# A change to a kernel

A Trainium2 kernel in raw Bass. Each change is traced through the code before it is run; then its result is given, and at the end why.

## The inputs

From the reference program:

~~~python
D_MODEL = 1024
BATCH = 1
SEQ = 512
DEPTH = 2
CHUNK = 64
N_MIXERS = 2
N_CONV_LAYERS = (DEPTH + 1) // 2
N_SSD_LAYERS = DEPTH // 2
N_MOD = 6
EPS = 1e-6
SC_WIDTH = 3
M_EXPAND = 2
M_D_INNER = M_EXPAND * D_MODEL
M_HEAD_DIM = 64
M_N_HEADS = M_D_INNER // M_HEAD_DIM
M_N_GROUPS = 8
M_HEADS_PER_GROUP = M_N_HEADS // M_N_GROUPS
M_D_STATE = 128
M_CONV_WIDTH = 4
M_CONV_DIM = M_D_INNER + 2 * M_N_GROUPS * M_D_STATE
M_IN_DIM = M_D_INNER + M_CONV_DIM + M_N_HEADS
SSD_CHUNK = CHUNK
D_FF = -(-8 * D_MODEL // (3 * 256)) * 256
DEPTH_2 = 1
ATTN_HEAD_DIM = 64
ATTN_WIDTH = D_MODEL // 2
ATTN_HEADS = ATTN_WIDTH // ATTN_HEAD_DIM
LEFT_CHUNKS = 8
BAND = (LEFT_CHUNKS + 1) * CHUNK
REL_CLIP = 128
N_REL = 2 * REL_CLIP + 1
DN_HEAD_DIM = 128
DN_WIDTH = D_MODEL - ATTN_WIDTH
DN_HEADS = DN_WIDTH // DN_HEAD_DIM
CONV_WIDTH = 4
MIX_WIDTH = ATTN_WIDTH + DN_WIDTH
IN_PROJ_WIDTH = 3 * ATTN_WIDTH + 4 * DN_WIDTH + 2 * DN_HEADS
PEER_HEADS = 8
PEER_KEY_DIM = 256
N_KEYS = 128
def setup_inputs(seed=0):
    out = dict(first_inputs(seed))
    for name, value in second_inputs(seed + 1).items():
        if name != "x":
            out[name + "_2"] = value
    return out
def setup_inputs(seed=0):
    import zlib
    import numpy as np
    out = dict(_drawn_inputs(seed))
    spreads = {}
    factors = {'m_conv_b': 5.794,
     'm_d': 3.007,
     'm_norm_g': 21.043,
     'norm1_gain_2': 8.0,
     'attn_q_gain_2': 8.0,
     'attn_k_gain_2': 8.0,
     'attn_out_gain_2': 64.0,
     'dn_a_log_2': 3.987,
     'dn_dt_bias_2': 3.005,
     'dn_out_gain_2': 22.99,
     'norm2_gain_2': 42.302,
     'peer_query_gain_2': 41.256,
     'attn_rel_bias_2': 5.626}
    for name, (base, spread) in spreads.items():
        noise = np.random.default_rng([zlib.crc32(name.encode()), seed]).standard_normal(out[name].shape)
        drawn = base * np.exp(spread * noise) if base else spread * noise
        out[name] = jnp.asarray(drawn.astype(out[name].dtype))
    for name, factor in factors.items():
        out[name] = (out[name] * factor).astype(out[name].dtype)
    return out
~~~

## The kernel

This version passes the check below. Parts that the changes do not touch are left out, as marked.

~~~python
from contextlib import ExitStack
import concourse.bass as bass
from concourse import mybir
ALU = mybir.AluOpType
ACT = mybir.ActivationFunctionType
F32 = mybir.dt.float32
F32R = mybir.dt.float32r
U32 = mybir.dt.uint32
AX_X = mybir.AxisListType.X
D = 1024
S = 512
FF = 2816
# ... lines 13 to 40 left out
    def at(self, key):
        return self.sem, self.value.get(key, 0)
# ... lines 43 to 52 left out
    def at(self, key):
        return self.value.get(key, (self.sems[0], 0))
# ... lines 55 to 90 left out
    def done(self, key):
        b, n = self.where.get(key, (0, -1))
        return self.sems[b], n + 1
# ... lines 94 to 99 left out
    def wait_ge(self, sem, value):
        if value > self.known.get(sem.name, 0):
            self.known[sem.name] = value
            if self.e is not None:
                self.e.wait_ge(sem, value)
# ... lines 105 to 161 left out
def build(nc, t, out):
    ctx = ExitStack()
    with ctx:
# ... lines 165 to 176 left out
        at = [0]
# ... lines 178 to 205 left out
        rst = [take(512) for _ in range(2)]
# ... lines 207 to 220 left out
        ps = Psum([psum[:, i, :] for i in range(8)], [new_sem(f"bank{i}_free") for i in range(8)], book)
# ... lines 222 to 226 left out
        PIECES, pc = [], {}
# ... lines 228 to 235 left out
        for kk in range(8):
# ... lines 237 to 248 left out
        for kk in range(16):
# ... lines 250 to 308 left out
        def act_ahead(e):
            p = nxt["act"]
            if p >= NSPLIT:
                return
            nxt["act"] += 1
            i, n = w_tile(p)
            e.wait_ge(*w_in.at(("w", p)))
            if p >= 3:
                e.wait_ge(*gemm.at(p - 3))
            e.act(w_r[:, i:i + n], raw[slot_of(NUMBER["w", p])][:, 0:n], ACT.Copy).then_inc(*w_hi.tick(p))
        def dve_ahead(e):
            while nxt["dve"] < len(LOADS):
                a = nxt["dve"]
                nxt["dve"] += 1
                kind, p = LOADS[a]
                if kind == "ada":
                    dve_ada(e, p, raw_first[slot_of(a)])
                    continue
                if p >= NSPLIT:
                    return
                i, n = w_tile(p)
                e.wait_ge(*w_hi.at(p))
                e.tt(w_r[:, i + 1024:i + 1024 + n], raw[slot_of(a)][:, 0:n], w_f[:, i:i + n],
                     ALU.subtract).then_inc(*w_lo.tick(p))
                return
# ... lines 334 to 376 left out
        def pe_after(e, p, banks):
            for j in FIN.get(p, ()):
                pe_fin(e, j, banks)
        def dve_after(e, p):
            for j in FIN.get(p, ()):
                dve_fin(e, j)
# ... lines 383 to 419 left out
        def act_rstd(e, name, last, n, r, width=512):
            e.wait_ge(*sq.done(last))
            e.act(r, ps[name][:, 0:width], ACT.Ln, bias=cc("eps"), scale=1.0 / n).then_inc(*ps.release(name))
            e.wait_ge(*ps.done(name))
            e.act(r, r, ACT.Exp, scale=-0.5).then_inc(*rs_ok.tick(name))
# ... lines 425 to 429 left out
        def act_pre(e, i):
            if i:
                act_ahead(e)
# ... lines 433 to 435 left out
            act_rstd(e, ("pre", i), ("pre", i, 7), D, rst[0])
# ... lines 437 to 440 left out
        def dve_pre(e, i):
            if i:
                dve_ahead(e)
            for k in range(10):
                if k < 8:
# ... lines 446 to 451 left out
                    e.stt(h_b(k), xT[:, k, :], pre(i, k), rst[0], ALU.mult, ALU.mult).then_inc(
# ... lines 453 to 459 left out
        def pe_first(e, i, keys):
# ... lines 461 to 468 left out
            for key in keys:
                pe_after(e, pc[key], ALL)
        def pe_out(e, i, groups, rhs, ready, norm=True, behind_first=None):
# ... lines 472 to 474 left out
            for kk in range(8):
                o = ps.claim(("y", i, kk), SEVEN)
                e.wait_ge(*ps.vacant(("y", i, kk)))
                for k0, nk in groups:
                    p = pc["out", i, kk, k0]
                    pe_gemm(e, p, o, rhs, k0, k0 == 0, k0 == groups[-1][0], ready if kk == 0 else None)
                    pe_after(e, p, SEVEN)
# ... lines 482 to 487 left out
        def act_out(e, i, groups):
            for kk in range(8):
                for k0, nk in groups:
                    act_ahead(e)
# ... lines 492 to 498 left out
            act_rstd(e, ("post", i), ("post", i, 7), D, rst[1])
# ... lines 500 to 503 left out
        def dve_out(e, i, groups):
            dve_derived_post(e, i)
            for kk in range(8):
                for k0, nk in groups:
                    dve_ahead(e)
                    dve_after(e, pc["out", i, kk, k0])
            e.wait_ge(*rs_ok.at(("post", i)))
            for k in range(9):
                if k < 8:
                    e.wait_ge(*ps.done(("y", i, k)))
                    e.tt(yT[:, k, :], yT[:, k, :], rst[1], ALU.mult).then_inc(*y_sc.tick((i, k)))
# ... lines 515 to 524 left out
        at[0] = BASE
# ... lines 526 to 530 left out
        def pe_conv(e):
            for kk in range(8):
                if kk == 0:
                    pe_first(e, 0, [("conv", 0, 0), ("conv", 0, 1)])
                for part in range(0 if kk else 2, 3):
# ... lines 536 to 539 left out
                    pe_after(e, p, ALL)
        def act_conv(e):
            for kk in range(8):
                v = cv[kk % 3]
                act_ahead(e)
# ... lines 545 to 548 left out
                act_ahead(e)
# ... lines 550 to 553 left out
                act_ahead(e)
                e.wait_ge(*ps.done(("conv", kk, 2)))
                e.act(u_r[:, kk, :], u, ACT.Copy).then_inc(*u_hi.tick(kk))
        def dve_conv(e):
            for kk in range(8):
                v, u = cv[kk % 3], ga["cu", kk]
                dve_ahead(e)
                dve_after(e, pc["conv", kk, 0])
                dve_ahead(e)
# ... lines 563 to 565 left out
                dve_after(e, pc["conv", kk, 1])
# ... lines 567 to 570 left out
                dve_ahead(e)
# ... lines 572 to 574 left out
                dve_after(e, pc["conv", kk, 2])
                e.wait_ge(*u_hi.at(kk))
                e.tt(ul_r[:, kk, :], u, u_f[:, kk, :], ALU.subtract).then_inc(*ga.release(("cu", kk)))
        at[0] = BASE
# ... lines 579 to 581 left out
        def pe_ffn(e, half):
            pe_first(e, half, [("ffn", half, 0, 0), ("ffn", half, 0, 1), ("ffn", half, 1, 0)])
            for kk in range(1, KF):
                for part in range(1 if kk == 1 else 0, 2):
# ... lines 586 to 589 left out
                    pe_after(e, pc[key], ALL)
        def act_ffn(e, half):
            for kk in range(KF):
                gate, up, use = ("ffn", half, kk, 0), ("ffn", half, kk, 1), ("fg", half, kk)
                if kk:
                    act_ahead(e)
# ... lines 596 to 599 left out
                act_ahead(e)
                e.wait_ge(*ps.done(up))
                e.act(a_r[:, kk, :], g, ACT.Copy).then_inc(*f_hi.tick((half, kk)))
        def dve_ffn(e, half):
            for kk in range(KF):
                gate, up, use = ("ffn", half, kk, 0), ("ffn", half, kk, 1), ("fg", half, kk)
                g = ga[use]
                if kk:
                    dve_ahead(e)
                dve_after(e, pc[gate])
                dve_ahead(e)
# ... lines 611 to 613 left out
                dve_after(e, pc[up])
# ... lines 615 to 618 left out
        at[0] = BASE
# ... lines 620 to 666 left out
            def done(ins):
                step[0] += 1
                ins.then_inc(*sig.tick((tag, "soft", step[0])))
                e.wait_ge(*sig.at((tag, "soft", step[0])))
# ... lines 671 to 708 left out
        def dve_dt(e):
            dve_after(e, pc["dt"])
# ... lines 711 to 716 left out
        def pe_xbc(e):
            pe_first(e, 2, ["dt", ("xbc", 0), ("xbc", 1)])
            for n in range(2, 32):
# ... lines 720 to 727 left out
                pe_after(e, p, ALL)
# ... lines 729 to 748 left out
        def act_xbc(e):
            for n in range(33):
# ... lines 751 to 754 left out
                if n < 32:
                    act_ahead(e)
# ... lines 757 to 759 left out
                if n:
                    e.wait_ge(*ps.done(("xbc", n - 1)))
                    e.act(xbc_out(n - 1), ga["xbc", n - 1], ACT.Silu).then_inc(*ga.release(("xbc", n - 1)))
        def dve_xbc(e):
            steps = dve_dt(e)
            for n in range(32):
                next(steps, None)
                dve_ahead(e)
                ct = xbc_ct(n)
                dve_taps(e, ("xbc", n), lambda tap: col[:, COL["mcw"] + 32 * tap + ct:COL["mcw"] + 32 * tap + ct + 1],
                         x_tap.at(("xbc", n)), x_conv)
                dve_after(e, pc["xbc", n])
        ITS = [(g, c) for g in range(8) for c in range(4)]
        ZB, RG = (2,), (3, 4, 5, 6, 7)
        s_pe, s_seg, s_min, s_exp, s_xdt, s_ce, s_xw, s_tg, s_y, s_st, s_pv, n_ok, o_hi, o_lo = [
            signal(n) for n in ("ssd_pairs", "ssd_seg", "ssd_min", "ssd_decay", "ssd_xdt", "ssd_ce", "ssd_xw",
                                "ssd_weights", "ssd_y", "ssd_states", "ssd_kept", "z_normed",
                                "o_hi", "o_lo")]
        quads = lambda a: a.rearrange("p (r n) -> p r n", r=4)
        def pe_ssd_a(e, n):
            g, c = ITS[n]
            cs = slice(128 * c, 128 * c + 128)
            k1, k2 = ("sa", n), ("sg", n)
            b1, b2 = ps.claim(k1, RG), ps.claim(k2, RG)
            e.wait_ge(*ps.vacant(k2))
            for r in range(4):
                e.mm(b2[:, 128 * r:128 * r + 128],
                     datok[:, c, 4 * g + r:4 * g + r + 1].broadcast_to([128, 128]), tri)
            e.wait_ge(*ps.vacant(k1))
            e.wait_ge(*ga.done(("xbc", 17 + 2 * g)))
            e.mm(b1[:, 0:128], BT[:, g, cs], CT[:, g, cs])
            e.tr(b1[:, 128:256], BT[:, g, cs], ident)
            for u in range(2):
                ins = e.tr(b1[:, 256 + 128 * u:384 + 128 * u], xs[:, 2 * g + u, cs], ident)
            ins.then_inc(*s_pe.tick(n))
        def dve_ssd_a(e, n):
            g, c = ITS[n]
            p = n % 3
            k1, k2 = ("sa", n), ("sg", n)
            hs = slice(4 * g, 4 * g + 4)
            cs = slice(128 * c, 128 * c + 128)
            e.wait_ge(*s_pe.at(n))
            if n >= 3:
                e.wait_ge(*s_y.at(n - 3))
            e.tt(quads(segb[p]), quads(ps[k2]), cstok[:, c, hs].unsqueeze(2).broadcast_to([128, 4, 128]),
                 ALU.subtract).then_inc(*s_seg.tick(n))
            e.tt(cbm[p], ps[k1][:, 0:128], tri, ALU.mult)
            e.wait_ge(*s_seg.at(n))
            e.ts(segb[p], segb[p], 0.0, ALU.min).then_inc(*s_min.tick(n))
            if n >= 3 and ITS[n - 3][1] < 3:
                e.wait_ge(*s_xw.at(n - 3))
            e.tt(quads(xdt[p]), quads(ps[k1][:, 256:512]), dttok[:, c, hs].unsqueeze(2).broadcast_to([128, 4, 64]),
                 ALU.mult).then_inc(*s_xdt.tick(n))
            if c:
                e.wait_ge(*ps.done(k2))
                e.tt(quads(ceb[p]), quads(ceb[p]), CT[:, g, cs].unsqueeze(1).broadcast_to([128, 4, 128]),
                     ALU.mult).then_inc(*s_ce.tick(n))
        def act_ssd_a(e, n):
            p = n % 3
            k1, k2 = ("sa", n), ("sg", n)
            e.wait_ge(*s_seg.at(n))
            if n >= 3:
                e.wait_ge(*s_y.at(n - 3))
            e.act(ceb[p], ps[k2], ACT.Exp).then_inc(*ps.release(k2))
            e.wait_ge(*s_min.at(n))
            e.act(segb[p], segb[p], ACT.Exp).then_inc(*s_exp.tick(n))
            e.wait_ge(*s_xdt.at(n))
            if n >= 3 and ITS[n - 3][1] < 3:
                e.wait_ge(*s_st.at(n - 3))
            e.act(btk[p], ps[k1][:, 128:256], ACT.Copy).then_inc(*ps.release(k1))
        def pool_ssd(e):
            for n in range(33):
                if norm_of(n) is not None:
                    pool_pair_sum(e, norm_of(n))
                g, c = ITS[n] if n < 32 else (0, 3)
                if c == 3:
                    continue
                p = n % 3
                e.wait_ge(*s_xdt.at(n))
                if n >= 3 and ITS[n - 3][1] < 3:
# ... lines 840 to 846 stand in the diff
            p = n % 3
            cs = slice(128 * c, 128 * c + 128)
            if c == 0:
                for u in range(2):
                    ps.claim(("sy", g, u), (u,))
                    e.wait_ge(*ps.vacant(("sy", g, u)))
            e.wait_ge(*s_tg.at(n))
            if c:
                e.wait_ge(*ps.done(("ss", g, c - 1)))
            for r in range(4):
                u, o = r // 2, 64 * (r % 2)
                y = ps["sy", g, u][o:o + 64, cs]
                ins = e.mm(y, xdt[p][:, 64 * r:64 * r + 64], segb[p][:, 128 * r:128 * r + 128], True, c == 0)
                if c:
                    ins = e.mm(y, st[g % 2][:, 64 * r:64 * r + 64], ceb[p][:, 128 * r:128 * r + 128], False, True)
            ins.then_inc(*s_y.tick(n))
            if c < 3:
                b = ps.claim(("ss", g, c), RG)
                e.wait_ge(*ps.vacant(("ss", g, c)))
                e.wait_ge(*ps.done(("sa", n)))
                e.wait_ge(*s_xw.at(n))
                e.mm(b[:, 0:256], btk[p], xw[p]).then_inc(*s_st.tick(n))
        def dve_ssd_b(e, n):
            g, c = ITS[n]
            p = n % 3
            e.wait_ge(*s_exp.at(n))
            e.tt(quads(segb[p]), quads(segb[p]), cbm[p].unsqueeze(1).broadcast_to([128, 4, 128]),
                 ALU.mult).then_inc(*s_tg.tick(n))
            kept = st[g % 2]
            if c == 3:
                e.wait_ge(*s_y.at(n))
                for u in range(2):
                    kk = 2 * g + u
                    e.stt(xs[:, kk, :], xs[:, kk, :], cc("md", kk), ps["sy", g, u], ALU.mult, ALU.add).then_inc(
                        *ps.release(("sy", g, u)))
            elif c:
                e.wait_ge(*s_y.at(n))
                e.tt(quads(kept), quads(kept), cdec[:, c, 4 * g:4 * g + 4].unsqueeze(2).broadcast_to([128, 4, 64]),
                     ALU.mult).then_inc(*s_pv.tick(n))
                e.wait_ge(*s_pv.at(n))
                e.wait_ge(*s_st.at(n))
                e.tt(kept, ps["ss", g, c][:, 0:256], kept, ALU.add).then_inc(*ps.release(("ss", g, c)))
        def act_ssd_b(e, n):
            g, c = ITS[n]
            if c == 0:
                e.wait_ge(*s_st.at(n))
                e.act(st[g % 2], ps["ss", g, 0][:, 0:256], ACT.Copy).then_inc(*ps.release(("ss", g, 0)))
        def pe_norm_pair(e, g, banks):
            o = ps.claim(("zn", g), banks)
            e.wait_ge(*ps.vacant(("zn", g)))
            e.wait_ge(*sq.done(("zn", g, 0)))
            pe_stat(e, ("zn", g, 1), o, ones, True, True)
        def pool_pair_sum(e, g):
            e.wait_ge(*sq_ok.at(("zn", g, 1)))
            e.tt(sq["zn", g, 1], sq["zn", g, 1], sq["zn", g, 0], ALU.add).then_inc(*sq.release(("zn", g, 0)))
        def act_pair_squares(e, g):
            for u in range(2):
                e.wait_ge(*ga.done(("z", 2 * g + u)))
                act_square(e, ("zn", g, u), xs[:, 2 * g + u, :])
        def dve_norm_pair(e, g):
            e.wait_ge(*rs_ok.at(("zn", g)))
            for u in range(2):
                kk = 2 * g + u
                e.stt(xs[:, kk, :], xs[:, kk, :], cc("mng", kk), rst[g % 2], ALU.mult, ALU.mult).then_inc(
                    *n_ok.tick(kk))
        def pe_z(e, kk, own):
            p = pc["z", kk]
            if own[0] == 0:
                ps.claim(("z", kk), ZB)
                e.wait_ge(*ps.vacant(("z", kk)))
            pe_gemm(e, p, ps["z", kk], hrhs, own=own)
        def act_z(e, kk):
            b = ga.claim(("z", kk), (0, 1, 2))
            e.wait_ge(*ga.vacant(("z", kk)))
            e.wait_ge(*gemm.at(pc["z", kk]))
            e.act(b, ps["z", kk], ACT.Silu).then_inc(*ps.release(("z", kk)))
        def dve_z(e, kk):
# ... lines 924 to 949 stand in the diff
                if norm_of(n) is not None:
                    act_pair_squares(e, norm_of(n))
                if n > 1:
                    act_ssd_b(e, n - 2)
                if second_of(n) is not None:
                    act_z(e, second_of(n))
                if n < 32:
                    act_ssd_a(e, n)
                if norm_of(n) is not None:
# ... lines 959 to 975 stand in the diff
                    dve_ssd_b(e, n - 2)
                if n < 32:
                    dve_ssd_a(e, n)
                if gate_of(n) is not None:
                    dve_z(e, gate_of(n))
                if apply_of(n) is not None:
                    dve_norm_pair(e, apply_of(n))
# ... lines 983 to 1006 stand in the diff
                e.wait_ge(*o_hi.at(kk))
                e.tt(ol_r[:, kk, :], xs[:, kk, :], o_f[:, kk, :], ALU.subtract).then_inc(*o_lo.tick(kk))
        orhs = lambda k: (o_r[:, k, :], ol_r[:, k, :])
        half_of = lambda f: slice(256 * f, 256 * f + 256)
        part = [slice(128 * j, 128 * j + 128) for j in range(4)]
        pairs = lambda a: a.rearrange("p (k n) -> p k n", k=2)
        merge = lambda a: a.rearrange("p k n -> p (k n)")
        v4 = lambda a: a.rearrange("p (h n) -> p h n", h=4)
        bc = lambda a: a.unsqueeze(2).broadcast_to([128, 4, 128])
        each = lambda a: a.unsqueeze(1).broadcast_to([128, 4, 128])
        tail = view("tail", LOW, WORDS - LOW, F32)
        t_at = [0]
        def room(n):
            a = t_at[0]
            t_at[0] += n
            assert t_at[0] <= WORDS - LOW, t_at[0]
            return tail[:, a:a + n]
        H = tiles(room(2048), 8)
        mixd = H[:, 0:4, :]
        Sst = room(512)
        qT = tiles(room(1024), 4)
        kT, vtok = [tiles(room(2048), 4) for _ in range(2)]
        over = room(8704)
        htk = [room(1024) for _ in range(2)]
        fin_out = room(1024)
        lvl = tiles(room(896), 7)
        keys = tiles(room(256), 2)
        iota, qrs = room(16), room(32)
        vals = tiles(room(256), 16)
        vidx = tiles(room(256).bitcast(U32), 16)
        vif = tiles(room(256), 16)
        tv = tiles(room(128), 8)
        tpos = tiles(room(128).bitcast(U32), 8)
        tab = room(128).bitcast(U32)
        taf, ea = room(128), room(128)
        sm8 = room(16)
        gates = [room(128) for _ in range(2)]
        eidx = [room(128).bitcast(U32) for _ in range(2)]
        dots = [room(GG) for _ in range(8)]
        halo = tiles(room(36), 12)
        pair_of = lambda a: a.rearrange("p (c h) -> p c h", c=2)
        btok, gtok, eg, eb, wk, gl = [pair_of(room(8)) for _ in range(6)]
        d_nega = room(1)
        sm = [room(4) for _ in range(4)]
        NRING = (WORDS - LOW - t_at[0]) // 2048
        ring_mem = [room(2048) for _ in range(NRING)]
        T = tiles(over[:, 4096:6144], 8)
        Sb = [over[:, 6144 + 512 * i:6656 + 512 * i] for i in range(3)]
        PT = [tiles(over[:, 7680 + 512 * i:8192 + 512 * i], 4) for i in range(2)]
        Q, K, V, Z = [tiles(over[:, 1024 * i:1024 * i + 1024], 4) for i in range(4)]
        SB = [over[:, 2048:4096], over[:, 0:2048]]
        nine = lambda a: [a[:, 512 * i:512 * i + 512] for i in range(9)]
        kv_mem = tail[:, 3584:7680]
        spare_set = [kv_mem[:, 512 * i:512 * i + 512] for i in range(8)] + [merge(H[:, 4:6, :])]
        first_set = [m[:, 512 * i:512 * i + 512] for m in ring_mem[0:3] for i in range(4)][0:9]
        SETS = [nine(over[:, 4096:8704]), first_set, nine(over[:, 4096:8704]), spare_set]
        bg_ = macc[0][:, 0:256]
        bT, gT = bg_[0:4, :], bg_[32:36, :]
        soft = [macc[0][32:36, 256:512], macc[1][32:36, 0:256], macc[1][32:36, 256:512]]
        R4 = [rst[0], rst[1], macc[0], macc[1]]
        Rb, Vn = macc
        diag = [tmp[i][:, 128 * j:128 * j + 128] for i in (6, 7) for j in range(4)]
        HB, AVB, ATB, QGB, SCB, QSB = (2, 3, 4, 5, 6, 7), (2,), (3, 4), (4, 5, 6), (2, 3), (7,)
        PJB = ((0, 1, 5, 6, 7), (5, 6, 7))
        rel_in, lvl_in, key_in = landed("rel_landed"), landed("levels_landed"), landed("keys_landed", 2)
        t_h, q_ok, rel_ok, keys_ok = [
            signal(n) for n in ("h_tail", "qk_normed", "rel_masked", "keys_scaled")]
        s_ok, s_max, s_e, s_nrm, s_t, av_ok, aog_ok = [
            signal(n) for n in ("scores", "score_max", "probs", "probs_normed", "probs_turned", "att_values",
                                "att_normed")]
        ba_act, ba_dve, ba_pe = signal("ba_act"), signal("ba_dve"), signal("ba_pe")
        d_conv, d_silu, d_ok = signal("dn_conv"), signal("dn_silu"), signal("dn_normed")
        turned, i_pe, i_dve = signal("kv_turned"), signal("inv_products"), signal("inv_masked")
        a_pe, a_dve, mix_ok = signal("adv_products"), signal("adv_updated"), signal("dn_mix")
        sc_pe, q_rs = signal("key_scores"), signal("query_rstd")
        k_dve, k_gate, idx_ok, gate_ok, sc_ok = [
            signal(n) for n in ("ranked", "gate_exp", "experts_found", "gates", "scores_in")]
        tk_pe, f_pe, f_g, f_add = [signal(n) for n in ("turned_h", "turned_x", "gate_row", "out_added")]
        g_dot, g_gelu, g_act, g_diag, g_mm = [
            signal(n) for n in ("dots", "gelu", "gated", "diag", "expert_added")]
# ... lines 1087 to 1122 left out
        def act_norm(e, i, f):
            for s in range(8):
# ... lines 1125 to 1129 left out
                if s == 4:
                    act_rstd(e, ("tn", i, f), ("tn", i, f, 3), D, rst[0][:, 0:256], 256)
# ... lines 1132 to 1135 left out
        def dve_norm(e, i, f):
            for s in range(8):
                for k in range(4 * (s - 5), 4 * (s - 5) + 4) if s in (5, 6) else ():
# ... lines 1139 to 1143 left out
                    e.stt(hrows(k), xT[:, k, half_of(f)], pre(i, k), rst[0][:, 0:256], ALU.mult, ALU.mult).then_inc(
# ... lines 1145 to 1175 left out
        def act_qkv(e, f):
            for s in range(15):
# ... lines 1178 to 1199 left out
                if 0 <= n < 8 and n % 2:
# ... lines 1201 to 1203 left out
                    act_rstd(e, ("rn", f, g), ("rn", f, g), 64, rst[g % 2])
                yield
        def dve_qkv(e, f):
            for s in range(15):
                n = s - 5
                if 0 <= n < 8 and n % 2:
                    g = n // 2
                    e.wait_ge(*rs_ok.at(("rn", f, g)))
                    for u in range(2):
                        m = 2 * g + u
                        d = qk_at(m, f)
                        e.stt(d, d, cc("qg") if m < 4 else cc("kg"), rst[g % 2][:, half_of(u)], ALU.mult,
# ... lines 1216 to 1317 left out
        def act_aog(e, f):
# ... lines 1319 to 1324 left out
            act_rstd(e, ("aog", f), ("aog", f, 1), 512, rst[0][:, 0:256], 256)
            yield from wait_steps(3)
        def dve_aog(e, f):
            yield from wait_steps(4)
            e.wait_ge(*rs_ok.at(("aog", f)))
            for k in range(4):
                e.stt(qT[:, k, :], qT[:, k, :], cc("aog", k), rst[0][:, 0:256], ALU.mult, ALU.mult).then_inc(
# ... lines 1332 to 1689 left out
        def act_post(e, f):
# ... lines 1691 to 1696 left out
            for g in range(2):
                act_rstd(e, ("dm", f, g), ("dm", f, g), 128, rst[g])
            yield from wait_steps(3)
        def dve_post(e, f):
            yield from wait_steps(3)
            for g in range(2):
                e.wait_ge(*rs_ok.at(("dm", f, g)))
                y = merge(mixd[:, 2 * g:2 * g + 2, :])
                e.stt(y, y, cc("dog"), rst[g], ALU.mult, ALU.mult).then_inc(*mix_ok.tick((f, g, 0)))
# ... lines 1706 to 2157 left out
        def pe_program(e):
# ... lines 2159 to 2169 left out
            pe_out(e, 2, MGROUPS, orhs, o_lo.at, behind_first=lambda: pe_norm_pair(e, 7, SEVEN))
# ... lines 2171 to 2175 left out
        def act_program(e):
# ... lines 2177 to 2182 left out
            act_ahead(e)
            act_ahead(e)
# ... lines 2185 to 2201 left out
        def dve_program(e):
# ... lines 2203 to 2208 left out
            dve_ahead(e)
            dve_ahead(e)
# ... lines 2211 to 2353 left out
~~~

## The check

Each version is built for the chip and then run in the instruction-level simulator with its race detector on. The run must end, and the outputs must be finite and agree with the reference within bounds. A version can fail by a data race, a semaphore race, a deadlock, NaN or inf, wrong values, a read of memory that it has not written, or a refusal by the build. The simulator fills memory that was never written with NaN and refuses most reads of bytes that still belong to an earlier tile.

## Change 1, to the kernel above

~~~diff
--- before.py
+++ after.py
@@ -840,7 +840,6 @@
                     e.wait_ge(*s_st.at(n - 3))
                 e.tt(quads(xw[p]), quads(xdt[p]), wtok[:, c, 4 * g:4 * g + 4].unsqueeze(2).broadcast_to([128, 4, 64]),
                      ALU.mult).then_inc(*s_xw.tick(n))
-            pool_pair_sum(e, 6)
             pool_pair_sum(e, 7)
         def pe_ssd_b(e, n):
             g, c = ITS[n]
@@ -924,26 +923,24 @@
             e.wait_ge(*ps.done(("z", kk)))
             e.tt(xs[:, kk, :], xs[:, kk, :], ga["z", kk], ALU.mult).then_inc(*ga.release(("z", kk)))
         FRONT, BACK = range(4), range(4, 8)
-        second_of = lambda n: (n - 6) // 2 if n > 5 and n % 2 == 0 else None
-        gate_of = lambda n: (n - 7) // 2 if n > 6 and n % 2 else None
-        norm_of = lambda n: (n - 6) // 4 - 1 if n > 9 and n % 4 == 2 else None
+        second_of = lambda n: (n - 4) // 2 if n > 3 and n % 2 == 0 else None
+        gate_of = lambda n: (n - 5) // 2 if n > 4 and n % 2 else None
+        norm_of = lambda n: (n - 8) // 4 if n > 7 and n % 4 == 0 else None
         apply_of = lambda n: norm_of(n - 1)
+        round_of = lambda n: range(4 * (n - 32), 4 * (n - 31)) if n >= 32 else ()
         def pe_ssd(e):
             for n in range(34):
                 if n < 32:
                     pe_ssd_a(e, n)
-                if n > 4:
-                    pe_z(e, (n - 5) // 2, FRONT if n % 2 else BACK)
+                if n > 2:
+                    pe_z(e, (n - 3) // 2, FRONT if n % 2 else BACK)
                 if n > 1:
                     pe_ssd_b(e, n - 2)
                 if norm_of(n) is not None:
                     pe_norm_pair(e, norm_of(n), RG)
                 if second_of(n) is not None:
                     pe_after(e, pc["z", second_of(n)], RG)
-            pe_z(e, 14, BACK)
-            pe_norm_pair(e, 6, RG)
-            pe_after(e, pc["z", 14], RG)
-            pe_z(e, 15, range(8))
+            pe_z(e, 15, BACK)
             pe_after(e, pc["z", 15], RG)
         def act_ssd(e):
             for n in range(34):
@@ -959,17 +956,14 @@
                     act_rstd(e, ("zn", norm_of(n)), ("zn", norm_of(n), 1), 256, rst[norm_of(n) % 2])
                 if second_of(n) is not None:
                     act_ahead(e)
+                act_o(e, round_of(n))
+            act_z(e, 15)
             act_ahead(e)
-            act_z(e, 14)
-            act_pair_squares(e, 6)
-            act_o(e, range(0, 4))
-            act_rstd(e, ("zn", 6), ("zn", 6, 1), 256, rst[0])
-            act_ahead(e)
-            act_z(e, 15)
+            act_o(e, range(8, 10))
             act_pair_squares(e, 7)
-            act_o(e, range(4, 10))
+            act_o(e, range(10, 14))
             act_rstd(e, ("zn", 7), ("zn", 7, 1), 256, rst[1])
-            act_o(e, range(10, 16))
+            act_o(e, range(14, 16))
         def dve_ssd(e):
             for n in range(34):
                 if n > 1:
@@ -983,24 +977,21 @@
                 if second_of(n) is not None:
                     dve_ahead(e)
                     dve_after(e, pc["z", second_of(n)])
+                dve_o(e, round_of(n))
+            dve_z(e, 15)
             dve_ahead(e)
-            dve_z(e, 14)
-            dve_o(e, range(0, 4))
-            dve_after(e, pc["z", 14])
-            dve_norm_pair(e, 6)
-            dve_ahead(e)
-            dve_z(e, 15)
             dve_after(e, pc["z", 15])
-            dve_o(e, range(4, 10))
-            dve_o(e, range(10, 12))
+            dve_o(e, range(8, 14))
             dve_norm_pair(e, 7)
-            dve_o(e, range(12, 16))
+            dve_o(e, range(14, 16))
         at[0] = hi_at
         o_f, o_r = [tiles(a, 16) for a in take_r(8192)]
         ol_r = tiles(take_r(8192, xs_at)[1], 16)
         def act_o(e, tiles_of):
             for kk in tiles_of:
                 e.wait_ge(*n_ok.at(kk))
+                e.wait_ge(*s_pe.at(31))
+                e.wait_ge(*s_ce.at(31))
                 e.act(o_r[:, kk, :], xs[:, kk, :], ACT.Copy).then_inc(*o_hi.tick(kk))
         def dve_o(e, tiles_of):
             for kk in tiles_of:
~~~

### Trace

1. Hunks in order.
- Pool: the tail `pool_pair_sum(e, 6)` goes. The `sq` tiles are involved.
- Lambdas: `second_of`, `gate_of` and `norm_of` each move two trips earlier, and `round_of` is new.
- PE: `pe_z` starts at n=3, and the tail shrinks to `pe_z(e, 15, BACK)`. Banks are 2 and RG.
- ACT: `act_o(e, round_of(n))` enters the loop, and the tail is reordered. It touches `ga`, `sq`, `rst`, `o_r`.
- DVE: `dve_o(e, round_of(n))` enters the loop and the tail is reordered. It touches `xs` and `ol_r`.
- `act_o` gains waits on `s_pe.at(31)` and `s_ce.at(31)`.

2. Index coverage. `pe_z` gives n=3 (kk=0 FRONT), n=4 (0 BACK), n=32 (14 BACK), n=33 (15 FRONT), then 15 BACK. `second_of` gives 4→0 and 32→14, with 15 in the tail. `gate_of` gives 5→0, 31→13, 33→14, with 15 in the tail. `norm_of` gives 8→0, 12→1, 32→6. `apply_of` gives 9→0, 33→6. Pool runs n up to 32, so pair 6 is summed in the loop and pair 7 after it. `round_of` gives tiles 0–3 at n=32 and 4–7 at n=33; the tails give 8–9, 10–13, 14–15 on ACT and 8–13, 14–15 on DVE. Each tile appears once, in increasing order, on both engines.

3. Weight look-ahead. The old loop called `act_ahead` and `dve_ahead` 14 times and the tail twice; the new one calls 15 and 1. `pe_after` and `dve_after` for z0..z15 also stay at sixteen. Relative to each of the z tiles 0 to 13 the distance is unchanged, because all of these moved by two trips. The counts agree.

4. Bank 2. `pe_z` for kk at n=2kk+3 waits for the release by `act_z(kk-1)` at n=2kk+2. At n=33, FRONT of 15 waits for `act_z(14)` on ACT at n=32, which needs z14 BACK, issued by PE at n=32. No cycle.

5. Gating order. For g=0, `dve_ssd_b(3)` writes xs tiles 0 and 1 at n=5, and `gate_of(5)=0` gates tile 0 in that same trip. Does anything order the `stt` before the in-place `tt` of `dve_z`? `dve_ssd_a(5)` stands between, and its `e.wait_ge(*s_seg.at(n))` waits on a DVE instruction issued after both `stt`s. DVE is strict FIFO in the Trainium skill's tensor-engine page, though that page gives no completion order for it; the two `stt`s and further full operations lie ahead. This reads as covered for g=0..6.

6. Last group. At n=33 there is no `dve_ssd_a`. DVE runs `stt` xs14, `stt` xs15, then `dve_z(14)`, whose only wait is `ps.done(("z", 14))`, met by ACT at n=32. So the read of xs14 has one intervening 512-column DVE operation and no semaphore. The Trainium skill's VectorE page says that a same-engine read after write is unsafe between consecutive operations, and that the semaphore or one intervening DVE operation removes the stale read. In the old order the path was `stt` 14, `stt` 15, `dve_z(13)`, `dve_ahead`, `dve_z(14)`. The printed waits there (`ps.done` for z13, `w_hi`, `ps.done` for z14) name no completion of the `stt` either; PE reaches z14 BACK after `s_y(31)`, which precedes the `stt`. The gap shrinks from at least three operations to one. By the page's measurement one is enough; how the race detector counts it is in left-out behaviour. This stays the open risk.

7. Tile 15: `dve_z(15)` in the tail follows `dve_norm_pair(6)` and `dve_o` waits, far behind its `stt`. Closed.

8. Norm 6. ACT at n=32 squares tiles 12 and 13 after `ga.done` of z13, gated by DVE at n=31. Pool at n=32 sums, PE at n=32 runs the statistic, ACT writes `rst[0]`, and DVE applies at n=33 after `rs_ok`. `rst[0]` was last read for pair 4 at n=25, long before z13's release. `rst[1]` for pair 7 follows the squares' wait on z15, later than pair 5's apply at n=29. Closed.

9. RG banks. Taking a rotating claim order, at n=8 the claims are sa8, sg8, the ss of item 6, zn0 and perhaps a fin bank. If the rotation holds, sg9 reuses a bank released by `act_ssd_a(8)`, which precedes `act_rstd` on ACT. ACT's rstd needs only PE's statistic, issued before sa9. The ss of item 6 is now a c=2 one, released by DVE in the same trip after `s_st(6)`. No loop of waits appears.

10. `act_o` in the loop. It waits on `n_ok`, then `s_pe.at(31)` and `s_ce.at(31)`. Both are ticked for n=31: `s_pe` always, `s_ce` since c=3. Does DVE reach `s_ce(31)` before needing `o_hi`? Yes, at n=31, while `dve_o` starts at n=32. No deadlock.

11. What does `o_r` at `hi_at` overlay? `o_r` holds 16×512 words; BT and CT as indexed hold 8×512 each, the same 8192 words. BT's readers are the `pe_ssd_a` instructions, and TensorE completes matmuls in program order, so `s_pe(31)` covers them. CT's other reader is the `ceb` multiply, covered by `s_ce(31)`. The definition of `hi_at` is left out. The old tiles 0–3 were written after `act_z(14)`, whose gemm followed `pe_ssd_b(31)`; that wider cover is gone for tiles 0–7. If the region held `segb`, `xdt` or `st`, this would race, but the two added waits name exactly the BT and CT readers.

12. `ol_r` at `xs_at`. `dve_o(kk)` overwrites xs tile kk after `o_hi(kk)`. PE transposes of tiles 0–7 ended by item 15, and the Pool engine reads only `sq`. Closed.

13. Tail. ACT does z15, then tiles 8–9 (n_ok from pair 4), squares of 7 (DVE `dve_z(15)` comes first in its tail), then 10–13 with 12 and 13 ready from n=33. DVE's `dve_o` 8–13 needs only those. `dve_norm_pair(7)` needs PE's pair 7, queued behind the first gemm group in `pe_out`; the old order gave tiles 0–11 before it and the new gives 0–13, so no tile it needs came later. Closed.

14. Weighing. Deadlock, space and semaphore counts show nothing. The riskiest new access is `dve_z(14)` at n=33, reading xs14 behind `stt` 14 with only `stt` 15 between; that intervening operation is what closes it. Second is `o_r` over an unseen region, closed by `s_pe.at(31)` and `s_ce.at(31)`. The forecast is a pass, with a data race as the main alternative.

Verdict before the run: it passes the check (chance of passing: 64 in 100).

### Result

The version failed with a data race.

~~~text
RaceCondition: Single-core race (core 0)
READ(region_51) without proper synchronization with prior op WRITE(region_51) which is DVE instruction #931, but this READ is only synchronized with DVE instructions through #930.
Prior Instruction I-19325 : DVE TensorScalarPtr wait:S[ssd_y]>=32 out=[dt.float32@region_51_set+7168:[[22920, 128], [1, 512]]] in=[dt.float32@region_51_set+7168:[[22920, 128], [1, 512]], dt.float32@arena_set+1150:[[15944, 128], [1, 1]], dt.float32@psum_set:[[4096, 128], [1, 512]]] op0=AluOpType.mult reverse0=False op1=AluOpType.add reverse1=False apply_transpose=False is_tensor_scalar_addr=False is_scalar_tensor_tensor=True is_tensor_tensor_scan=False negate_second_output=False  update:S[bank0_free]++1
Current Instruction I-19328 : DVE TensorTensor wait:S[bank2_free]>=34 out=[dt.float32@region_51_set+7168:[[22920, 128], [1, 512]]] in=[dt.float32@region_51_set+7168:[[22920, 128], [1, 512]], dt.float32@arena_set+11846:[[15944, 128], [1, 512]]] op=AluOpType.mult  update:S[ga1_free]++1
~~~

## Trying a fix

Step 6 found it: region_51_set+7168 is xs tile 14, I-19325 its `stt` (DVE #931), I-19328 `dve_z(14)`, synchronised through #930. Step 7's tile 15 likewise lacks a named completion. Waiting inside `dve_z` on the `("sy", g, u)` release covers both.

~~~diff
--- before.py
+++ after.py
@@ -922,4 +922,5 @@
         def dve_z(e, kk):
             e.wait_ge(*ps.done(("z", kk)))
+            e.wait_ge(*ps.done(("sy", kk // 2, kk % 2)))
             e.tt(xs[:, kk, :], xs[:, kk, :], ga["z", kk], ALU.mult).then_inc(*ga.release(("z", kk)))
         FRONT, BACK = range(4), range(4, 8)
~~~

Each gate now waits for the bank release that its own tile's `stt` increments on completion, and that `stt` is always issued earlier on DVE, so no deadlock follows. The next use of bank 0 or 1 should wait for the same release, so later increments are ordered. No count or space changes. The remaining risk is a fault behind this one, chiefly the early `o_r` writes over the region at `hi_at`, whose definition is left out. Chance of passing: 83 in 100.

The patched version passed the check.

The pass confirms that a wait on the `stt`'s own release satisfies the check, with the early `act_o` and `dve_o` rounds kept; the patched version was not run on a chip. It cures the fault for the check and gives up no part of the change. For the gates of groups 0 to 6 the wait is redundant beside `s_seg`. The wait for tile 15 was not tested alone.

## Why change 1 failed

The deciding rule, from the message, is that queue order on one engine does not synchronise a read with a write; a wait that covers the completion of the write, or of a later compute instruction in the same queue, does. In groups 0 to 6 the `s_seg` wait of `dve_ssd_a`, issued between the two operations, gave that cover. After the last group no `dve_ssd_a` runs.

For a chip, the Trainium skill's VectorE page calls same-engine read-after-write unsafe, but measures that one intervening DVE operation removes the stale read. The tile 15 `stt` intervenes.

On a chip. Only the checker objects to this; by the code and the pages no harm to the result on a chip follows (not run).

The trace in hindsight. Step 14 went wrong in its weighing. Step 6 had found the exact pair and left it as the open risk, and step 14 then wrote "that intervening operation is what closes it". A measurement of the chip was taken as the rule of a race detector. The same VectorE page says that AWS's compiler treats such a pair as needing a semaphore, and the `s_seg` and `s_pv` waits of this kernel make DVE wait on its own increments.

Step 5 had found the real cover, `s_seg`, and step 6 noted that there is no `dve_ssd_a` at n=33; together they give the failure.

Step 7 closed tile 15 as "far behind its `stt`", which is distance and not a wait. The message does not report that pair; the patched version also gives it a wait, on bank 1.

Step 12 is wrong in saying that the Pool engine reads only `sq`: `pool_ssd` also reads `xdt` and `wtok` to write `xw`. The printed Pool code names no `xs` tile, so this slip did not decide the run.

In the kernel before the change `dve_z(13)` and `dve_ahead(e)` came before `dve_z(14)`. Step 6 names no wait there that covers the `stt`, and the runs do not settle what did.

To carry over. When a change moves an in-place DVE operation nearer to the DVE write that it reads, name the semaphore wait that covers that write on the last trip too, where a neighbouring block that carried the wait may not run. Intervening operations may spare the chip but did not satisfy this detector.
